# A change to a kernel

A Trainium2 kernel in raw Bass. Each change is traced through the code before it is run; then its result is given, and at the end why.

## The inputs

From the reference program:

~~~python
D_MODEL = 1024
BATCH = 1
SEQ = 512
DEPTH = 1
GRID_W = 64
CTX_LEN = 256
N_HEADS = 8
QK_NOPE_DIM = 128
ROPE_DIM = 64
V_HEAD_DIM = 128
QK_HEAD_DIM = QK_NOPE_DIM + ROPE_DIM
Q_LORA_RANK = 256
KV_LORA_RANK = 128
ROPE_BASE = 10000.0
ATTN_SCALE = QK_HEAD_DIM ** -0.5
Q_BLOCK = 128
POOL_WINDOWS = (2, 4, 8, 16)
POOL_GROUPS = 4
POOL_WIDTH = D_MODEL
POOL_GROUP_DIM = POOL_WIDTH // POOL_GROUPS
N_BRANCHES = 2
KV_IN = KV_LORA_RANK + ROPE_DIM
Q_OFF = KV_IN
POOL_OFF = Q_OFF + Q_LORA_RANK
GATE_OFF = POOL_OFF + POOL_WIDTH
IN_WIDTH = GATE_OFF + N_BRANCHES * D_MODEL
PEER_HEADS = 8
N_KEYS = 128
N_EXPERTS = N_KEYS * N_KEYS
PEER_QDIM = 256
PEER_HALF = PEER_QDIM // 2
PEER_TOPK = 16
TOKEN_CHUNK = 128
EPS = 1e-6
kernel_name = "hybrid_mla_pool_peer_dit_block"
_drawn_inputs = setup_inputs
def setup_inputs(seed: int = 0) -> dict:
    key = jax.random.key(seed)
    ks = jax.random.split(key, 22)
    f32 = jnp.float32
    def nrm(k, shape, scale):
        return jax.random.normal(k, shape, f32) * scale
    def gain(k, shape):
        return 1.0 + 0.1 * jax.random.normal(k, shape, f32)
    return {
        "x": nrm(ks[0], (BATCH, SEQ, D_MODEL), 1.0),
        "c": nrm(ks[1], (BATCH, D_MODEL), 1.0),
        "ctx": nrm(ks[2], (BATCH, CTX_LEN, D_MODEL), 1.0),
        "c_ctx": nrm(ks[3], (D_MODEL,), 1.0),
        "w_ada": nrm(ks[4], (DEPTH, D_MODEL, 6 * D_MODEL), 0.5 * D_MODEL ** -0.5),
        "b_ada": nrm(ks[5], (DEPTH, 6 * D_MODEL), 0.01),
        "g_mix_pre": gain(ks[6], (DEPTH, D_MODEL)),
        "g_mix_post": gain(ks[7], (DEPTH, D_MODEL)),
        "g_ffn_pre": gain(ks[8], (DEPTH, D_MODEL)),
        "g_ffn_post": gain(ks[9], (DEPTH, D_MODEL)),
        "w_in": nrm(ks[10], (DEPTH, D_MODEL, IN_WIDTH), D_MODEL ** -0.5),
        "g_q_lora": gain(ks[11], (DEPTH, Q_LORA_RANK)),
        "w_uq": nrm(ks[12], (DEPTH, Q_LORA_RANK, N_HEADS * QK_HEAD_DIM), Q_LORA_RANK ** -0.5),
        "g_kv_lora": gain(ks[13], (DEPTH, KV_LORA_RANK)),
        "w_ukv": nrm(ks[14], (DEPTH, KV_LORA_RANK, N_HEADS * (QK_NOPE_DIM + V_HEAD_DIM)), KV_LORA_RANK ** -0.5),
        "w_pool": nrm(ks[15], (DEPTH, POOL_GROUPS, POOL_GROUP_DIM, POOL_GROUP_DIM), POOL_GROUP_DIM ** -0.5),
        "pool_scale": gain(ks[16], (DEPTH, POOL_WIDTH)),
        "w_out": nrm(ks[17], (DEPTH, D_MODEL, D_MODEL), D_MODEL ** -0.5),
        "peer_wq": nrm(ks[18], (DEPTH, D_MODEL, PEER_HEADS * PEER_QDIM), D_MODEL ** -0.5),
        "peer_keys": nrm(ks[19], (DEPTH, 2, N_KEYS, PEER_HALF), PEER_HALF ** -0.5),
        "peer_u": nrm(ks[20], (DEPTH, N_EXPERTS, D_MODEL), D_MODEL ** -0.5),
        "peer_v": nrm(ks[21], (DEPTH, N_EXPERTS, D_MODEL), D_MODEL ** -0.5),
    }
def setup_inputs(seed=0):
    import zlib
    import numpy as np
    out = dict(_drawn_inputs(seed))
    spreads = {}
    factors = {'g_q_lora': 3.154}
    for name, (base, spread) in spreads.items():
        noise = np.random.default_rng([zlib.crc32(name.encode()), seed]).standard_normal(out[name].shape)
        drawn = base * np.exp(spread * noise) if base else spread * noise
        out[name] = __import__('jax').numpy.asarray(drawn.astype(out[name].dtype))
    for name, factor in factors.items():
        out[name] = (out[name] * factor).astype(out[name].dtype)
    return out
~~~

## The kernel

This version passes the check below. Parts that the changes do not touch are left out, as marked.

~~~python
import concourse.bass as bass
from concourse import mybir
from contextlib import ExitStack
F32 = mybir.dt.float32
F32R = mybir.dt.float32r
U32 = mybir.dt.uint32
ALU = mybir.AluOpType
ACT = mybir.ActivationFunctionType
AX = mybir.AxisListType
P = 128
D = 1024
KC = D // P
T = 512
TT = T // P
C = 256
CT = C // P
KEYS = T + C
H = 8
KT = KEYS // P
# ... lines 20 to 23 left out
PH = 8
NK = 128
TOPK = 16
EPS = 1e-6
JT = 128
G_TOK = 8
G_BLK = 64
G_FIRST = 44
G_STEPS = G_BLK // G_TOK
G_PIECE = NK // G_STEPS
ADA_W = 256
ADA_PE = 2 * D // ADA_W
# ... lines 36 to 38 left out
R_WPOOL = 28
R_WOUT = R_WPOOL + 2
R_WQ = R_WOUT + KC
R_U = R_WQ + 2 * PH
# ... lines 43 to 54 left out
        self.eng, self.sem, self.n = eng, sem, 0
# ... lines 56 to 60 left out
    def link(self, ins):
        self.add(ins)
        self.sync()
def build(nc, a, out):
    ctx = ExitStack()
    with ctx:
        arena_bytes = nc.sbuf_bytes_remaining // 64 * 64
        ctx.enter_context(nc.sbuf_tensor("arena", [P, arena_bytes // 4], F32))
# ... lines 69 to 81 left out
        sb = Region(0)
        ident = sb("ident", [P, P])
        ones = sb("ones", [P, P])
# ... lines 85 to 89 left out
        modf = sb("modf", [P, 4 * KC])
        a_mix = sb("a_mix", [P, KC, 2])
        a_ffn = sb("a_ffn", [P, KC])
# ... lines 93 to 98 left out
        rs = sb("rs", [P, 8])
# ... lines 100 to 103 left out
        g_row = sb("g_row", [P, 2, D])
        x_sb = sb("x_sb", [P, TT, D])
# ... lines 106 to 108 left out
        ht_hi = sb("ht_hi", [P, KC, T], F32R)
        ht_lo = sb("ht_lo", [P, KC, T], F32R)
        S = sb.at
        over = Region(S - 2 * 4 * KC * T)
        ada_h = [over(f"ada_h{b}", [P, KC, ADA_W]) for b in range(4)]
        sb = Region(S)
# ... lines 115 to 124 left out
        diag = Region(sb.at)("diag", [P, 2, D])
# ... lines 126 to 141 left out
        gates = sb("gates", [P, 2 * KC, T])
        over = Region(sb.at - 4 * 2 * KC * T)
        xn = over("xn", [P, TT + CT, D])
        ctx_sb = over("ctx_sb", [P, CT, D])
# ... lines 146 to 148 left out
        sb = Region(S)
# ... lines 150 to 162 left out
        v_hi = sb("v_hi", [P, KT, P], F32R)
# ... lines 164 to 172 left out
        assert sb.at <= KV_AT, (sb.at, KV_AT)
        sb = Region(S)
# ... lines 175 to 181 stand in the diff
        q_lo = [sb(f"q_lo{b}", [P, T], F32R) for b in range(2)]
        keys_raw = sb("keys_raw", [P, 2, NK])
        keys_hi = sb("keys_hi", [P, 2, NK], F32R)
        keys_lo = sb("keys_lo", [P, 2, NK], F32R)
        sb = Region(S + 4 * TT * 2 * PH * NK + 4 * 4 * T + 3 * 4 * 2 * NK)
# ... lines 187 to 213 left out
        sb = Region(S)
# ... lines 215 to 219 left out
        sb = Region(KEEP_END)
# ... lines 221 to 223 left out
        sb = Region(S)
# ... lines 225 to 229 left out
        ps = ctx.enter_context(nc.psum_tensor("ps", [P, 8, 512], F32))
        def bank(n, w=512):
            return ps[:, n, 0:w]
        def banks2(n, w):
            return ps[:, n:n + 2, :].rearrange("p a b -> p (a b)")[:, 0:w]
        def col(name, n=0):
            at = COL_AT[name] + n
            return cols[:, at:at + 1]
        gh_d = nc.dram_tensor("gelu_scratch", [JT, P, T], F32).ap()
        g_d = nc.dram_tensor("gate_scratch", [T // G_BLK, P, NK, G_BLK], F32).ap()
        def sem(name):
            return ctx.enter_context(nc.semaphore(name))
        cond_in, crow_in, const_in, x_in, keys_in = map(sem, ("cond_in", "crow_in", "const_in", "x_in", "keys_in"))
        ring_in = [sem(f"ring_in{b}") for b in range(2)]
        ring_hi, ring_lo, ring_used = sem("ring_hi"), sem("ring_lo"), sem("ring_used")
# ... lines 245 to 257 left out
        pooled_ready, pooled_hi, pooled_lo, pmix_used = map(
            sem, ("pooled_ready", "pooled_hi", "pooled_lo", "pmix_used"))
        diag_ready, rows_done, rows_ready = sem("diag_ready"), sem("rows_done"), sem("rows_ready")
        wqk_in, wv_in, wqk_hi_s, wqk_lo_s, wv_hi_s, wv_lo_s = map(
            sem, ("wqk_in", "wv_in", "wqk_hi_s", "wqk_lo_s", "wv_hi_s", "wv_lo_s"))
        pj_done, pj_hi, pj_free = sem("pj_done"), sem("pj_hi"), sem("pj_free")
        qr_rotated = sem("qr_rotated")
        s_done, max_ready, exp_ready, prob_ready = map(sem, ("s_done", "max_ready", "exp_ready", "prob_ready"))
        pt_turned, pt_hi_s, pt_lo_s = sem("pt_turned"), sem("pt_hi_s"), sem("pt_lo_s")
# ... lines 267 to 273 stand in the diff
        gh_stored = [sem(f"gh_stored{b}") for b in range(2)]
        g_stored = [sem(f"g_stored{b}") for b in range(2)]
        logits_ready, exp_all, sel_ready, sel_turned = map(sem, ("logits_ready", "exp_all", "sel_ready", "sel_turned"))
        kt_ready, eqj_ready, oh_ready, oh_lo_ready, g_built, g_lo_ready, g_copied = map(
            sem, ("kt_ready", "eqj_ready", "oh_ready", "oh_lo_ready", "g_built", "g_lo_ready", "g_copied"))
        def g_parts():
# ... lines 280 to 286 stand in the diff
                                       ("wq", R_WQ, 2 * PH), ("u", R_U, JT), ("v", R_V, JT)):
                if first <= t0 and t0 + n <= first + count:
                    return a[name], t0 - first
            raise AssertionError(t0)
        @block.sync
        def _(sp):
# ... lines 293 to 296 left out
            def ring_at(t):
                src, off = ring_src(t, 1)
                ring(t, off, src, t % 2, first=t < 2)
            def ada_row_load(c, b):
                if isinstance(c, int) and c < 2:
                    sp.wait_ge(mod_done, c + 1)
                else:
# ... lines 304 to 313 stand in the diff
                for b in range(2):
                    ring(2 * i + 2 + b, 2 * i + 2 + b, a["w_in"], b)
            ring_at(R_GATES)
            ring_at(R_GATES + 1)
            with sp.Fori(0, 7) as i:
# ... lines 319 to 346 left out
            def u_step(half, b):
                j = 2 * half + b
                ring(R_U + 2 + j, j + 2, a["u"], b)
                store_gelu(j, b)
# ... lines 351 to 353 left out
            def g_store(blk, piece, bb):
                sp.wait_ge(g_copied, (blk + 1) * G_STEPS)
                ns = bass.ds(G_PIECE * piece, G_PIECE)
                sp.dma_start(g_d[bass.ds(blk, 1), :, ns, :].rearrange("o p n t -> (o p) n t"),
                             g_blk[bb][:, ns, :]).then_inc(g_stored[bb], 16)
            with sp.Fori(0, T // G_BLK // 2) as q:
                for bb in range(2):
                    with sp.Fori(0, G_STEPS // 2) as i:
# ... lines 362 to 368 stand in the diff
                sp.wait_ge(g_stored[b], 16 * T // G_BLK // 2 * G_STEPS)
                sp.wait_ge(gh_stored[b], 16 * 2)
# ... lines 371 to 378 stand in the diff
            store_gelu(JT - 1, 1)
            for b in range(2):
                sp.wait_ge(gh_stored[b], 16 * JT // 2)
            with sp.Fori(0, JT // 4 - 1) as i:
                for q in range(2):
# ... lines 384 to 386 left out
                    sp.wait_ge(a_ready, 4 * i + 2 * q + 2)
                    pair_load(2 * i + q + 2, q)
# ... lines 389 to 395 stand in the diff
        def _(pool):
            def lo(t, b):
                pool.wait_ge(ring_hi, t + 1)
                nc.gpsimd.tensor_tensor(w_lo[b][:, :], w_raw[b][:, :], w_hi[b][:, :].bitcast(F32),
                                        ALU.subtract).then_inc(ring_lo, 1)
            def head_lo(h):
                pool.wait_ge(wqk_hi_s, h + 1)
                nc.gpsimd.tensor_tensor(wqk_lo[:, :], wqk_raw[:, :], wqk_hi[:, :].bitcast(F32),
                                        ALU.subtract).then_inc(wqk_lo_s, 1)
                pool.wait_ge(wv_hi_s, h + 1)
# ... lines 406 to 411 stand in the diff
                nc.gpsimd.tensor_tensor(hc_lo[:, k, :], ctmp[k % 2][:, :], hc_hi[:, k, :].bitcast(F32),
# ... lines 413 to 427 stand in the diff
                pool.wait_ge(eqj_ready, u + 1)
                nc.gpsimd.tensor_tensor(oh_j[b][:, :, 1, :], eq_j[b][:, :, :],
                                        kt_glo[:, bass.ds(G_TOK * u, G_TOK)].unsqueeze(2).to_broadcast([P, G_TOK, NK]),
                                        ALU.mult).then_inc(oh_lo_ready, 1)
            onehot_lo(0, 0)
            onehot_lo(1, 1)
            with pool.Fori(1, T // G_TOK // 2) as i:
                for b in range(2):
                    lo(R_U + G_FIRST + 2 * i + b, b)
                    onehot_lo(2 * i + b, b)
# ... lines 438 to 443 stand in the diff
            def hi(half, b, first=False):
                act.wait_ge(ring_in[b], 16 * half + 16)
                if not first:
# ... lines 447 to 454 stand in the diff
            act.dma_start(iota[:, :], a["iota"]).then_inc(const_in, 16)
# ... lines 456 to 460 left out
            for n in range(TT + CT):
                src = x_sb[:, n, :] if n < TT else ctx_sb[:, n - TT, :]
                step.add(nc.scalar.activation(xn[:, n, :], src, ACT.Square, accum_out=ss[:, n:n + 1]))
            step.sync()
            act.wait_ge(const_in, 96)
            nc.scalar.activation(std[:, 0:6], ss[:, 0:6], ACT.Sqrt, scale=1.0 / D, bias=col("eps")).then_inc(xstd_ready, 1)
# ... lines 467 to 477 stand in the diff
                    if s and k == 0:
                        act.wait_ge(ct_ready, KC)
                    nc.scalar.activation(dst[:, k, :], xn_t[:, k, t0:t0 + n], ACT.Identity,
                                         scale=a_mix[:, k, s:s + 1], bias=modc[:, k, s:s + 1]).then_inc(ht_hi_ready, 1)
            hi(1, 0)
# ... lines 483 to 516 left out
            nc.scalar.activation(cqn_hi[:, :, :], cq[:, :, :], ACT.Copy).then_inc(split_hi, 1)
            def gate_tile(half, b):
                n = 2 * half + b
                act.wait_ge(ring_used, R_GATES + n + 1)
# ... lines 521 to 529 stand in the diff
                    act.wait_ge(pj_done, before)
                nc.scalar.activation(wqk_hi[:, :], wqk_raw[:, :], ACT.Copy).then_inc(wqk_hi_s, 1)
            def wv_split(h):
                act.wait_ge(wv_in, 16 * h + 16)
                nc.scalar.activation(wv_hi[:, :], wv_raw[:, :], ACT.Copy).then_inc(wv_hi_s, 1)
            def pj(n, dst, src):
                act.wait_ge(pj_done, n + 1)
                nc.scalar.activation(dst, src, ACT.Copy).then_inc(pj_hi, 1)
            def prob_exp(s, qt, first=False):
# ... lines 539 to 541 left out
                nc.scalar.activation(prob[qt % 2][:, :], banks2(2 * (qt % 2), KEYS), ACT.Exp, scale=SCALE,
                                     bias=nmax[:, qt:qt + 1], accum_out=rsum[:, qt:qt + 1]).then_inc(exp_ready, 1)
            def pt_hi_copy(s, qt):
                act.wait_ge(pt_turned, s + 1)
                nc.scalar.activation(pt_hi[:, :, qt * P:(qt + 1) * P], banks2(4, KEYS).rearrange("p (k q) -> p k q", q=P),
# ... lines 547 to 553 stand in the diff
                act.wait_ge(qr_rotated, h + 1)
                nc.scalar.activation(qr_hi[:, :], qr_f[:, :], ACT.Copy).then_inc(pj_hi, 1)
            def k_part(n):
                pj(n + 2, k_hi[:, 0:T], bank(7))
            def k_ctx_part(n):
                pj(n + 3, k_hi[:, T:KEYS], bank(6, C))
            def mrg_hi_copy(h):
                act.wait_ge(mrg_ready, h + 1)
                nc.scalar.activation(ht_hi[:, bass.ds(h, 1), :].rearrange("p o t -> p (o t)"), mrg[:, :],
                                     ACT.Copy).then_inc(pj_hi, 1)
            def head(h, n, head0=False, last=False):
                s = 4 * h
                if not last:
# ... lines 567 to 580 stand in the diff
                if not last:
                    qk_part(h + 1, n + 3)
                    k_part(n + 3)
                pt_hi_copy(s + 3, 3)
                if not last:
# ... lines 586 to 602 stand in the diff
            head(H - 1, 7 * (H - 1) + 3, last=True)
            mrg_hi_copy(H - 1)
            for k in range(KC):
                hi(R_WOUT // 2 + 1 + k // 2, k % 2)
            def y_std(tt):
                if tt < TT - 1:
                    act.wait_ge(y_done, tt + 1)
                else:
                    act.wait_ge(ring_used, R_WQ)
                step.link(nc.scalar.activation(junk[:, :], banks2(2 * tt, D), ACT.Square, accum_out=ss[:, tt:tt + 1]))
# ... lines 613 to 619 stand in the diff
            y_std(0)
            for tt in range(1, TT):
                y_std(tt)
                xm_std(tt - 1)
# ... lines 624 to 630 stand in the diff
            nc.scalar.activation(keys_hi[:, :, :], keys_raw[:, :, :], ACT.Copy).then_inc(keys_hi_s, 1)
            def route(half, b, first=False):
                m = 2 * half + b
                act.wait_ge(ring_used, R_WQ + m + 1)
# ... lines 635 to 692 left out
        def _(dve):
            step = Steps(dve, dve_step)
# ... lines 695 to 697 left out
            for n in range(TT + CT):
                src = x_sb[:, n, :] if n < TT else ctx_sb[:, n - TT, :]
# ... lines 700 to 713 left out
            for k in range(KC):
# ... lines 715 to 717 left out
                v.tensor_scalar(htmp[k % 2][:, :], xn_t[:, k, 0:T], a_mix[:, k, 0:1], modc[:, k, 0:1],
                                ALU.mult, ALU.add).then_inc(htmp_ready, 1)
                v.tensor_scalar(ctmp[k % 2][:, :], xn_t[:, k, T:KEYS], a_mix[:, k, 1:2], modc[:, k, 1:2],
                                ALU.mult, ALU.add).then_inc(htmp_ready, 1)
                dve.wait_ge(htmp_ready, 2 * k + 1)
# ... lines 723 to 731 stand in the diff
            dve.wait_ge(kvq_copied, 3)
            v.tensor_tensor(sq[:, 0:KEYS], ckv[:, :], ckv[:, :], ALU.mult)
            v.tensor_tensor(sq[:, KEYS:KEYS + 2 * T], cq.rearrange("p a t -> p (a t)"), cq.rearrange("p a t -> p (a t)"),
                            ALU.mult).then_inc(sq_ready, 1)
# ... lines 736 to 788 left out
            for n, (m0, name) in enumerate(((0, "g_mix_post"), (3 * KC, "g_ffn_post"))):
                g = cols[:, COL_AT[name]:COL_AT[name] + KC]
                step.add(v.tensor_tensor(gcol[:, n, :], modf[:, m0:m0 + KC], g, ALU.mult))
            step.sync()
            for n in range(2):
# ... lines 794 to 803 stand in the diff
            rot_q = rot[:, 0:T]
            def row_max(s, qt, cnt):
                dve.wait_ge(s_done, s + 1)
                cnt.link(v.tensor_reduce(rowmax[:, qt:qt + 1], banks2(2 * (qt % 2), KEYS), AX.X, ALU.max))
                v.tensor_scalar(nmax[:, qt:qt + 1], rowmax[:, qt:qt + 1], -SCALE, None, ALU.mult).then_inc(max_ready, 1)
            def norm_rows(s, qt, cnt):
                dve.wait_ge(exp_ready, s + 1)
                cnt.link(v.reciprocal(rinv[:, qt:qt + 1], rsum[:, qt:qt + 1]))
                v.tensor_scalar(prob[qt % 2][:, :], prob[qt % 2][:, :], rinv[:, qt:qt + 1], None,
                                ALU.mult).then_inc(prob_ready, 1)
            def pt_lo_part(s, qt):
                dve.wait_ge(pt_hi_s, s + 1)
# ... lines 816 to 833 stand in the diff
                s = 4 * h
                row_max(s, 0, cnt)
                row_max(s + 1, 1, cnt)
# ... lines 837 to 851 stand in the diff
                    pj_lo(n + 5, k_lo[:, 0:T], bank(7), k_hi[:, 0:T])
# ... lines 853 to 865 stand in the diff
            with dve.Fori(1, H - 1) as h:
                cnt = Steps(dve, dve_step)
                cnt.n = h * PER_HEAD + (n0 - PER_HEAD)
# ... lines 869 to 881 stand in the diff
                v.tensor_scalar(xm_n[:, tt, :], x_sb[:, tt, :], rs2[:, tt:tt + 1], None, ALU.mult).then_inc(xmn_ready, 1)
            dve.wait_ge(rows_ready, 2)
            mid(0)
            for tt in range(1, TT):
                mid(tt)
# ... lines 887 to 895 stand in the diff
                dve.wait_ge(q_hi_s, m + 1)
                v.tensor_tensor(q_lo[b][:, :], bank(b), q_hi[b][:, :].bitcast(F32), ALU.subtract).then_inc(q_lo_s, 1)
            with dve.Fori(0, PH) as i:
# ... lines 899 to 1023 left out
            with dve.Fori(1, JT // 4) as i:
                for n in range(4):
                    weigh(4 * i + n, i, n % 2, n // 2)
# ... lines 1027 to 1034 stand in the diff
            mm = nc.tensor.matmul
            def mod(c):
                pe.wait_ge(ada_in[c], 16)
                for k in range(KC):
                    ins = mm(ps[0:2, c // 2, (c % 2) * ADA_W:(c % 2 + 1) * ADA_W], silu[:, k, :], ada_pe[c][:, k, :],
                             start=(k == 0), stop=(k == KC - 1))
                ins.then_inc(mod_done, 1)
# ... lines 1042 to 1051 stand in the diff
                return ins
            pe.wait_ge(silu_ready, 1)
# ... lines 1054 to 1057 left out
            for k in range(KC):
                for s, (t0, tn) in enumerate(((0, TT), (TT, CT))):
                    if k >= 2:
                        pe.wait_ge((xt_ready, ct_ready)[s], k - 1)
                    for n in range(tn):
                        ins = nc.tensor.transpose(ps[:, 4 + 2 * (k % 2) + s, n * P:(n + 1) * P],
# ... lines 1064 to 1068 left out
            for m in range(2 * KC):
                if m % 4 == 0:
                    pe.wait_ge(mod_copied, m // 4 + 1)
                ins = nc.tensor.transpose(ps[:, 4, 2 * m:2 * m + 2], mod_row[:, m * P:(m + 1) * P], ident[0:2, 0:2])
            ins.then_inc(mod_turned, 1)
            for t in range(2):
                ring_wait(t)
                for k in range(KC):
                    ks = slice(k * P, (k + 1) * P)
                    for dst, hi_t, lo_t, ready in ((bank(2 * t), ht_hi, ht_lo, ht_lo_ready),
# ... lines 1079 to 1081 left out
                        for q, (w, m) in enumerate(((w_hi[t], hi_t), (w_hi[t], lo_t), (w_lo[t], hi_t))):
                            ins = mm(dst, w[:, ks], m[:, k, :], start=(k == 0 and q == 0), stop=(k == KC - 1 and q == 2))
# ... lines 1084 to 1141 left out
            def values(h, k0, kn, dst):
                pe.wait_ge(wv_lo_s, h + 1)
                for k in range(k0, k0 + kn):
                    ks = slice(k * P, (k + 1) * P)
                    ins = three(dst[:, (k - k0) * P:(k - k0 + 1) * P],
# ... lines 1147 to 1155 left out
            def keys(h):
                wk = slice(4 * P, 5 * P)
                pe.wait_ge(qr_rotated, h + 1)
                three(bank(7), [(wqk_hi[:, wk], wqk_lo[:, wk], kvn_hi[:, 0:T], kvn_lo[:, 0:T])]).then_inc(pj_done, 1)
            def keys_ctx(n):
                wk = slice(4 * P, 5 * P)
                pe.wait_ge(pj_free, n)
                three(bank(6, C), [(wqk_hi[:, wk], wqk_lo[:, wk], kvn_hi[:, T:KEYS], kvn_lo[:, T:KEYS])]).then_inc(pj_done, 1)
            def head(h, n, head0=False, last=False):
# ... lines 1165 to 1180 left out
                if not last:
                    queries(h + 1, n)
                    keys(h + 1)
# ... lines 1184 to 1193 stand in the diff
                if m % 4 == 0:
                    ring_wait(t)
# ... lines 1196 to 1200 left out
                for k in range(2):
                    at = (g % 2) * 512 + k * 256 + half * P
                    for w, x in ((w_hi[b], ht_hi), (w_hi[b], ht_lo), (w_lo[b], ht_hi)):
                        ins = mm(bank(m % 6), w[:, at:at + P], x[:, 2 * g + k, :], start=(q == 0), stop=(q == 5))
# ... lines 1205 to 1221 stand in the diff
            head(H - 1, 7 * (H - 1) + 3, last=True)
            pe.wait_ge(pt_lo_s, 4 * H)
            three(bank(6), [(v_hi[:, k, :], v_lo[:, k, :], pt_hi[:, k, :], pt_lo[:, k, :])
                            for k in range(KT)]).then_inc(pj_done, 1)
            def rows(b, sh, sl, start, stop, done=None):
                for tt in range(TT):
                    ts = slice(tt * P, (tt + 1) * P)
                    for q, (s_, w_) in enumerate(((sh, w_hi[b]), (sh, w_lo[b]), (sl, w_hi[b]))):
                        for dh in range(2):
                            ins = mm(bank(2 * tt + dh), s_[:, ts], w_[:, dh * 512:(dh + 1) * 512],
# ... lines 1232 to 1235 left out
            pe.wait_ge(pj_free, 7 * H)
            for k in range(KC):
                t = R_WOUT + k
                ring_wait(t)
                last = k == KC - 1
# ... lines 1241 to 1257 stand in the diff
                    pe.wait_ge(sc_copied, m - 1)
                for tt in range(TT):
                    ts = slice(tt * P, (tt + 1) * P)
                    ins = three(ps[:, 2 + b, tt * P:(tt + 1) * P],
# ... lines 1262 to 1282 left out
            def gate_matrices(u, b, first=False):
# ... lines 1284 to 1287 left out
                for q in range(G_TOK):
                    ins = mm(ps[:, q // 2, (q % 2) * 2 * NK:(q % 2 + 1) * 2 * NK], oh_i[b][:, q, :],
# ... lines 1290 to 1405 left out
~~~

## The check

Each version is built for the chip and then run in the instruction-level simulator with its race detector on. The run must end, and the outputs must be finite and agree with the reference within bounds. A version can fail by a data race, a semaphore race, a deadlock, NaN or inf, wrong values, a read of memory that it has not written, or a refusal by the build. The simulator fills memory that was never written with NaN and refuses most reads of bytes that still belong to an earlier tile. The race detector takes semaphore waits and drains, with what follows from them, as order. Queue order serves between TensorE's matmuls and transposes, except in the row-tile case below; on another engine it does not order a compute instruction's write after an earlier compute instruction's read, whatever the distance. It also counts as data races, when nothing orders them, two engines on one PSUM bank and 32-partition quadrant, reads included; two matmuls from different row tiles of one tiling mode into one bank and quadrant; and two Pool instructions in which different Q7 cores both read or both write the same 16 partitions, the cores being counted from each operand's start partition. A wait on an engine's compute instruction covers its earlier compute instructions. Most reads of SBUF or PSUM bytes last written under another tensor's name are refused, padding included.

## Change 1, to the kernel above

~~~diff
--- before.py
+++ after.py
@@ -175,7 +175,7 @@
         s_sb = sb("s_sb", [P, TT, 2 * PH, NK])
         xm_n = sb("xm_n", [P, TT, D])
         ytmp = [sb(f"ytmp{b}", [P, D]) for b in range(2)]
-        ftmp = [sb(f"ftmp{b}", [P, T]) for b in range(2)]
+        ftmp = [sb(f"ftmp{b}", [P, T]) for b in range(4)]
         junk = sb("junk", [P, D])
         sb = Region(S + 4 * TT * 2 * PH * NK)
         q_hi = [sb(f"q_hi{b}", [P, T], F32R) for b in range(2)]
@@ -267,7 +267,8 @@
         mrg_ready = sem("mrg_ready")
         y_done, ystd_ready, xmid_ready, xmstd_ready, xmn_ready = map(
             sem, ("y_done", "ystd_ready", "xmid_ready", "xmstd_ready", "xmn_ready"))
-        hf_turned, hf_hi_ready, hf_lo_ready = sem("hf_turned"), sem("hf_hi_ready"), sem("hf_lo_ready")
+        hf_turned, hf_hi_ready, hf_lo_even, hf_lo_odd, ytmp_ready, xmid_even, ftmp_ready = map(
+            sem, ("hf_turned", "hf_hi_ready", "hf_lo_even", "hf_lo_odd", "ytmp_ready", "xmid_even", "ftmp_ready"))
         keys_hi_s, keys_lo_s = sem("keys_hi_s"), sem("keys_lo_s")
         q_hi_s, q_lo_s, sc_done, sc_copied = map(sem, ("q_hi_s", "q_lo_s", "sc_done", "sc_copied"))
         gelu_done = sem("gelu_done")
@@ -280,7 +281,8 @@
             return ps[:, 0:4, :].rearrange("p a x -> p (a x)").rearrange("p (t s n) -> p t s n", s=2, n=NK)
         pair_in = [sem(f"pair_in{b}") for b in range(2)]
         a_ready, a_hi_s, a_lo_s = sem("a_ready"), sem("a_hi_s"), sem("a_lo_s")
-        o_done, ostd_ready, out_ready, out_stored = map(sem, ("o_done", "ostd_ready", "out_ready", "out_stored"))
+        o_done, ostd_ready, otmp_ready, out_even, out_ready, out_stored = map(
+            sem, ("o_done", "ostd_ready", "otmp_ready", "out_even", "out_ready", "out_stored"))
         block = ctx.enter_context(nc.Block())
         def ring_src(t0, n):
             for name, first, count in (("w_in", R_IN, 28), ("w_pool", R_WPOOL, 2), ("w_out", R_WOUT, KC),
@@ -304,10 +306,13 @@
                     sp.wait_ge(modf_done, 2 * c - 2)
                 sp.dma_start(ada[b].rearrange("p k n -> p (k n)"),
                              a["w_ada_r"][bass.ds(c, 1)].rearrange("o p n -> (o p) n")).then_inc(ada_in[b], 16)
+            sp.dma_start(x_sb[:, :, :], a["x"].rearrange("(a p) d -> p a d", p=P)).then_inc(x_in, 16)
+            sp.dma_start(ctx_sb[:, :, :], a["ctx"].rearrange("(a p) d -> p a d", p=P)).then_inc(x_in, 16)
             for c in range(ADA_PE):
                 sp.dma_start(ada_pe[c].rearrange("p k n -> p (k n)"), a["w_ada_c"][c]).then_inc(ada_in[c], 16)
-            ring_at(0)
-            ring_at(1)
+                if c == ADA_PE - 3:
+                    ring_at(0)
+                    ring_at(1)
             ada_row_load(0, 0)
             ada_row_load(1, 1)
             with sp.Fori(0, R_GATES // 2 - 1) as i:
@@ -362,7 +367,7 @@
                         for b in range(2):
                             u_step((G_FIRST + G_STEPS) // 2 + (2 * q + bb) * (G_STEPS // 2) + i, b)
                             g_store(2 * q + bb, 2 * i + b, bb)
-            with sp.Fori((G_FIRST + G_STEPS + T // G_TOK) // 2, JT // 2 - 1) as i:
+            with sp.Fori((G_FIRST + G_STEPS + T // G_TOK) // 2, JT // 2 - 3) as i:
                 u_step(i, 0)
                 u_step(i, 1)
             for b in range(2):
@@ -371,8 +376,10 @@
             def pair_load(p, b):
                 sp.dma_start(gh_in[b][:, :, :], gh_d[bass.ds(2 * p, 2)].rearrange("j p t -> p j t")).then_inc(pair_in[b], 16)
                 sp.dma_start(g_in[b][:, :, :, :], g_d[:, :, bass.ds(2 * p, 2), :].rearrange("k p j t -> p k j t")).then_inc(pair_in[b], 16)
-            pair_load(0, 0)
-            pair_load(1, 1)
+            for p in range(2):
+                pair_load(p, p)
+                for b in range(2):
+                    u_step(JT // 2 - 3 + p, b)
             ring_at(R_V)
             store_gelu(JT - 2, 0)
             ring_at(R_V + 1)
@@ -389,7 +396,7 @@
             ring_at(R_END - 2)
             ring_at(R_END - 1)
             for tt in range(TT):
-                sp.wait_ge(out_ready, tt + 1)
+                sp.wait_ge(out_even if tt % 2 == 0 else out_ready, tt // 2 + 1)
                 sp.dma_start(out[tt * P:(tt + 1) * P, :], x_sb[:, tt, :]).then_inc(out_stored, 16)
             sp.wait_ge(out_stored, 16 * TT)
         @block.gpsimd
@@ -406,6 +413,8 @@
                 nc.gpsimd.tensor_tensor(wv_lo[:, :], wv_raw[:, :], wv_hi[:, :].bitcast(F32),
                                         ALU.subtract).then_inc(wv_lo_s, 1)
             nc.gpsimd.memset(ones[:, :], 1.0).then_inc(ones_ready, 1)
+            lo(0, 0)
+            lo(1, 1)
             for k in range(KC):
                 pool.wait_ge(htmp_ready, 2 * k + 2)
                 pool.wait_ge(ht_hi_ready, 2 * k + 2)
@@ -413,15 +422,28 @@
                                         ALU.subtract).then_inc(hc_lo_ready, 1)
             nc.gpsimd.memset(poolx[:, :, 0:PAD], 0.0)
             nc.gpsimd.memset(poolx[:, :, PAD + T:], 0.0).then_inc(pads_ready, 1)
-            with pool.Fori(0, R_WOUT // 2) as i:
+            with pool.Fori(1, R_WPOOL // 2) as i:
                 lo(2 * i, 0)
                 lo(2 * i + 1, 1)
+            lo(R_WPOOL, 0)
             head_lo(0)
+            lo(R_WPOOL + 1, 1)
             lo(R_WOUT, 0)
             lo(R_WOUT + 1, 1)
             with pool.Fori(1, H) as h:
                 head_lo(h)
-            with pool.Fori(R_WOUT // 2 + 1, (R_U + G_FIRST) // 2 + 1) as i:
+            with pool.Fori(R_WOUT // 2 + 1, R_WQ // 2 + 1) as i:
+                lo(2 * i, 0)
+                lo(2 * i + 1, 1)
+            for tt in range(0, TT, 2):
+                pool.wait_ge(ytmp_ready, tt + 1)
+                nc.gpsimd.tensor_tensor(x_sb[:, tt, :], x_sb[:, tt, :], ytmp[0][:, :], ALU.add).then_inc(xmid_even, 1)
+            for k in range(1, KC, 2):
+                pool.wait_ge(ftmp_ready, k + 1)
+                pool.wait_ge(hf_hi_ready, k + 1)
+                nc.gpsimd.tensor_tensor(ht_lo[:, k, :], ftmp[k % 4][:, :], ht_hi[:, k, :].bitcast(F32),
+                                        ALU.subtract).then_inc(hf_lo_odd, 1)
+            with pool.Fori(R_WQ // 2 + 1, (R_U + G_FIRST) // 2 + 1) as i:
                 lo(2 * i, 0)
                 lo(2 * i + 1, 1)
             def onehot_lo(u, b):
@@ -438,6 +460,9 @@
             with pool.Fori((R_U + G_FIRST + T // G_TOK) // 2, R_END // 2) as i:
                 lo(2 * i, 0)
                 lo(2 * i + 1, 1)
+            for tt in range(0, TT, 2):
+                pool.wait_ge(otmp_ready, tt // 2 + 1)
+                nc.gpsimd.tensor_tensor(x_sb[:, tt, :], x_sb[:, tt, :], ytmp[0][:, :], ALU.add).then_inc(out_even, 1)
         @block.scalar
         def _(act):
             step = Steps(act, act_step)
@@ -447,8 +472,6 @@
                     act.wait_ge(ring_used, 2 * half + b - 1)
                 nc.scalar.activation(w_hi[b][:, :], w_raw[b][:, :], ACT.Copy).then_inc(ring_hi, 1)
             act.dma_start(cond[:, :, :], a["cond"]).then_inc(cond_in, 16)
-            act.dma_start(x_sb[:, :, :], a["x"].rearrange("(a p) d -> p a d", p=P)).then_inc(x_in, 16)
-            act.dma_start(ctx_sb[:, :, :], a["ctx"].rearrange("(a p) d -> p a d", p=P)).then_inc(x_in, 16)
             act.dma_start(cols[:, :], a["cols"]).then_inc(const_in, 16)
             act.dma_start(ident[:, :], a["ident"]).then_inc(const_in, 16)
             act.dma_start(fold[:, :], a["fold"]).then_inc(const_in, 16)
@@ -467,11 +490,11 @@
             for k in range(KC):
                 act.wait_ge(x_turned, 2 * k + 1)
                 nc.scalar.activation(xn_t[:, k, 0:T], bank(4 + 2 * (k % 2)), ACT.Copy).then_inc(xt_ready, 1)
+            hi(0, 0, True)
+            hi(0, 1, True)
             for n in range(4):
                 act.wait_ge(mod_done, 2 * n + 2)
                 nc.scalar.activation(mod_row[:, n * 512:(n + 1) * 512], ps[0:2, n, :], ACT.Copy).then_inc(mod_copied, 1)
-            hi(0, 0, True)
-            hi(0, 1, True)
             act.wait_ge(amix_ready, 2)
             for k in range(KC):
                 for s, (t0, n, dst) in enumerate(((0, T, ht_hi), (T, C, hc_hi))):
@@ -521,9 +544,10 @@
                 nc.scalar.activation(gates[:, bass.ds(n, 1), :].rearrange("p o t -> p (o t)"),
                                      bank(b), ACT.Sigmoid).then_inc(tile_copied, 1)
                 hi(R_GATES // 2 + 1 + half, b)
-            with act.Fori(0, 8) as i:
+            with act.Fori(0, 7) as i:
                 gate_tile(i, 0)
                 gate_tile(i, 1)
+            gate_tile(7, 0)
             def wqk_split(h, before=None):
                 act.wait_ge(wqk_in, 16 * h + 16)
                 if before is not None:
@@ -547,7 +571,7 @@
                                      ACT.Copy).then_inc(pt_hi_s, 1)
             def gate_rows(n):
                 act.wait_ge(rows_done, n + 1)
-                nc.scalar.activation(g_row[:, n, :], banks2(4 * (1 - n), D), ACT.Copy).then_inc(rows_ready, 1)
+                nc.scalar.activation(g_row[:, n, :], banks2(2 + 2 * n, D), ACT.Copy).then_inc(rows_ready, 1)
             def qk_part(h, n):
                 act.wait_ge(pj_done, n + 2)
                 nc.scalar.activation(qn_hi[:, :], bank(6), ACT.Copy).then_inc(pj_hi, 1)
@@ -567,14 +591,14 @@
                     wqk_split(h + 1, 4 if head0 else n)
                 prob_exp(s, 0, head0)
                 prob_exp(s + 1, 1, head0)
+                pt_hi_copy(s, 0)
                 if not head0:
                     mrg_hi_copy(h - 1)
-                pt_hi_copy(s, 0)
                 prob_exp(s + 2, 2)
                 pj(n + 1, v_hi[:, 0:4, :], bank(7).rearrange("p (k v) -> p k v", v=P))
                 pt_hi_copy(s + 1, 1)
+                pj(n + 2, v_hi[:, 4:6, :], bank(6, C).rearrange("p (k v) -> p k v", v=P))
                 prob_exp(s + 3, 3)
-                pj(n + 2, v_hi[:, 4:6, :], bank(6, C).rearrange("p (k v) -> p k v", v=P))
                 if not last:
                     wv_split(h + 1)
                 pt_hi_copy(s + 2, 2)
@@ -586,17 +610,22 @@
                     k_ctx_part(n + 3)
             wqk_split(0)
             wv_split(0)
-            for g in range(4):
+            gate_tile(7, 1)
+            def pooled_split(g):
                 act.wait_ge(pooled_ready, g + 1)
                 nc.scalar.activation(ht_hi[:, 2 * g:2 * g + 2, :], poolx[:, 2 * g:2 * g + 2, PAD:PAD + T],
                                      ACT.Copy).then_inc(pooled_hi, 1)
+            pooled_split(0)
+            gate_rows(0)
+            pooled_split(1)
+            gate_rows(1)
             qk_part(0, 0)
-            hi(R_WOUT // 2, 0)
-            gate_rows(0)
+            pooled_split(2)
+            pooled_split(3)
             k_part(0)
             k_ctx_part(0)
+            hi(R_WOUT // 2, 0)
             hi(R_WOUT // 2, 1)
-            gate_rows(1)
             head(0, 3, head0=True)
             with act.Fori(1, H - 1) as h:
                 head(h, 7 * h + 3)
@@ -613,7 +642,7 @@
                 nc.scalar.activation(std[:, tt:tt + 1], ss[:, tt:tt + 1], ACT.Sqrt, scale=1.0 / D,
                                      bias=col("eps")).then_inc(ystd_ready, 1)
             def xm_std(tt):
-                act.wait_ge(xmid_ready, tt + 1)
+                act.wait_ge(xmid_even if tt % 2 == 0 else xmid_ready, tt // 2 + 1)
                 step.link(nc.scalar.activation(junk[:, :], x_sb[:, tt, :], ACT.Square, accum_out=ss2[:, tt:tt + 1]))
                 nc.scalar.activation(std2[:, tt:tt + 1], ss2[:, tt:tt + 1], ACT.Sqrt, scale=1.0 / D,
                                      bias=col("eps")).then_inc(xmstd_ready, 1)
@@ -624,7 +653,7 @@
             xm_std(TT - 1)
             for k in range(KC):
                 act.wait_ge(hf_turned, k + 1)
-                nc.scalar.activation(ht_hi[:, k, :], bank(k % 4), ACT.Identity, scale=a_ffn[:, k:k + 1],
+                nc.scalar.activation(ht_hi[:, k, :], bank(k), ACT.Identity, scale=a_ffn[:, k:k + 1],
                                      bias=modf[:, KC + k:KC + k + 1]).then_inc(hf_hi_ready, 1)
             act.dma_start(keys_raw[:, :, :], a["keys"]).then_inc(keys_in, 16)
             act.wait_ge(keys_in, 16)
@@ -723,9 +752,6 @@
                 dve.wait_ge(ht_hi_ready, 2 * k + 1)
                 v.tensor_tensor(ht_lo[:, k, :], htmp[k % 2][:, :], ht_hi[:, k, :].bitcast(F32),
                                 ALU.subtract).then_inc(ht_lo_ready, 1)
-            def turned_lo(dst, src, scale, shift, tmp, hi_view):
-                step.link(v.tensor_scalar(tmp, src, scale, shift, ALU.mult, ALU.add))
-                return v.tensor_tensor(dst, tmp, hi_view.bitcast(F32), ALU.subtract)
             dve.wait_ge(ring_used, 2)
             v.tensor_tensor(krt[:, 0:T], bank(2), rot[:, 0:T], ALU.mult)
             v.tensor_tensor(krt[:, T:KEYS], bank(3, C), rot[:, T:KEYS], ALU.mult).then_inc(krt_ready, 1)
@@ -794,10 +820,14 @@
                 for k in range(KC):
                     v.tensor_scalar(diag[:, n, k * P:(k + 1) * P], ident[:, :], gcol[:, n, k:k + 1], None,
                                     ALU.mult).then_inc(diag_ready, 1)
-            for g in range(4):
+            def pooled_part(g):
                 dve.wait_ge(pooled_hi, g + 1)
                 v.tensor_tensor(ht_lo[:, 2 * g:2 * g + 2, :], poolx[:, 2 * g:2 * g + 2, PAD:PAD + T],
                                 ht_hi[:, 2 * g:2 * g + 2, :].bitcast(F32), ALU.subtract).then_inc(pooled_lo, 1)
+            def pooled_mix(m):
+                dve.wait_ge(ring_used, R_WPOOL + m // 4 + 1)
+                v.scalar_tensor_tensor(out=gates[:, KC + m, :], in0=bank(m % 6), scalar=col("pool_scale", m),
+                                       in1=gates[:, KC + m, :], op0=ALU.mult, op1=ALU.mult).then_inc(pmix_used, 1)
             def pj_lo(n, dst, src, hi_view):
                 dve.wait_ge(pj_hi, n + 1)
                 v.tensor_tensor(dst, src, hi_view.bitcast(F32), ALU.subtract).then_inc(pj_free, 1)
@@ -816,18 +846,20 @@
                 q = slice(qt * P, (qt + 1) * P)
                 v.tensor_tensor(pt_lo[:, :, q], banks2(4, KEYS).rearrange("p (k q) -> p k q", q=P),
                                 pt_hi[:, :, q].bitcast(F32), ALU.subtract).then_inc(pt_lo_s, 1)
-            def merge(h, n, cnt):
+            def merge_gated(h, n, cnt):
                 dve.wait_ge(pj_done, n + 1)
                 cnt.link(v.tensor_tensor(mrg[:, :], bank(6), gates[:, bass.ds(h, 1), :].rearrange("p o t -> p (o t)"), ALU.mult))
                 v.tensor_tensor(mrg[:, :], mrg[:, :], gates[:, bass.ds(KC + h, 1), :].rearrange("p o t -> p (o t)"),
                                 ALU.add).then_inc(mrg_ready, 1)
+            def merge_lo(h, n):
                 dve.wait_ge(pj_hi, n + 1)
                 v.tensor_tensor(ht_lo[:, bass.ds(h, 1), :].rearrange("p o t -> p (o t)"), mrg[:, :],
                                 ht_hi[:, bass.ds(h, 1), :].rearrange("p o t -> p (o t)").bitcast(F32),
                                 ALU.subtract).then_inc(pj_free, 1)
-            def qk(h, n):
+            def rotate(h, n):
                 dve.wait_ge(pj_done, n + 1)
                 v.tensor_tensor(qr_f[:, :], bank(7), rot_q, ALU.mult).then_inc(qr_rotated, 1)
+            def qk(h, n):
                 pj_lo(n, qn_lo[:, :], bank(6), qn_hi[:, :])
                 pj_lo(n + 1, qr_lo[:, :], qr_f[:, :], qr_hi[:, :])
             def head(h, n, cnt, head0=False, last=False):
@@ -837,15 +869,19 @@
                 norm_rows(s, 0, cnt)
                 norm_rows(s + 1, 1, cnt)
                 if not head0:
-                    merge(h - 1, n, cnt)
+                    merge_gated(h - 1, n, cnt)
                 pt_lo_part(s, 0)
                 row_max(s + 2, 2, cnt)
+                if not head0:
+                    merge_lo(h - 1, n)
                 pj_lo(n + 1, v_lo[:, 0:4, :], bank(7).rearrange("p (k v) -> p k v", v=P), v_hi[:, 0:4, :])
+                norm_rows(s + 2, 2, cnt)
                 pt_lo_part(s + 1, 1)
-                norm_rows(s + 2, 2, cnt)
                 row_max(s + 3, 3, cnt)
                 pj_lo(n + 2, v_lo[:, 4:6, :], bank(6, C).rearrange("p (k v) -> p k v", v=P), v_hi[:, 4:6, :])
                 pt_lo_part(s + 2, 2)
+                if not last:
+                    rotate(h + 1, n + 3)
                 norm_rows(s + 3, 3, cnt)
                 if not last:
                     qk(h + 1, n + 3)
@@ -853,13 +889,18 @@
                 pt_lo_part(s + 3, 3)
                 if not last:
                     pj_lo(n + 6, k_lo[:, T:KEYS], bank(6, C), k_hi[:, T:KEYS])
+            pooled_part(0)
+            pooled_part(1)
+            rotate(0, 0)
             qk(0, 0)
-            for m in range(KC):
-                dve.wait_ge(ring_used, R_WPOOL + m // 4 + 1)
-                v.scalar_tensor_tensor(out=gates[:, KC + m, :], in0=bank(m % 6), scalar=col("pool_scale", m),
-                                       in1=gates[:, KC + m, :], op0=ALU.mult, op1=ALU.mult).then_inc(pmix_used, 1)
+            pooled_part(2)
+            pooled_part(3)
             pj_lo(2, k_lo[:, 0:T], bank(7), k_hi[:, 0:T])
+            for m in range(4):
+                pooled_mix(m)
             pj_lo(3, k_lo[:, T:KEYS], bank(6, C), k_hi[:, T:KEYS])
+            for m in range(4, KC):
+                pooled_mix(m)
             head(0, 3, step, head0=True)
             PER_HEAD = 9
             n0 = step.n
@@ -869,13 +910,19 @@
                 head(h, 7 * h + 3, cnt)
             step.n = n0 + (H - 2) * PER_HEAD
             head(H - 1, 7 * (H - 1) + 3, step, last=True)
-            merge(H - 1, 7 * H + 3 - 4, step)
+            merge_gated(H - 1, 7 * H - 1, step)
+            merge_lo(H - 1, 7 * H - 1)
             def mid(tt):
                 dve.wait_ge(ystd_ready, tt + 1)
                 step.link(v.reciprocal(rs[:, tt:tt + 1], std[:, tt:tt + 1]))
-                step.link(v.scalar_tensor_tensor(out=ytmp[tt % 2][:, :], in0=banks2(2 * tt, D), scalar=rs[:, tt:tt + 1],
-                                                 in1=g_row[:, 0, :], op0=ALU.mult, op1=ALU.mult))
-                v.tensor_tensor(x_sb[:, tt, :], x_sb[:, tt, :], ytmp[tt % 2][:, :], ALU.add).then_inc(xmid_ready, 1)
+                if tt >= 2:
+                    dve.wait_ge(xmid_even if tt % 2 == 0 else xmid_ready, tt // 2)
+                v.scalar_tensor_tensor(out=ytmp[tt % 2][:, :], in0=banks2(2 * tt, D), scalar=rs[:, tt:tt + 1],
+                                       in1=g_row[:, 0, :], op0=ALU.mult, op1=ALU.mult).then_inc(ytmp_ready, 1)
+                if tt % 2 == 1:
+                    dve.wait_ge(ytmp_ready, tt + 1)
+                if tt % 2 == 1:
+                    v.tensor_tensor(x_sb[:, tt, :], x_sb[:, tt, :], ytmp[tt % 2][:, :], ALU.add).then_inc(xmid_ready, 1)
             def mid_norm(tt):
                 dve.wait_ge(xmstd_ready, tt + 1)
                 step.link(v.reciprocal(rs2[:, tt:tt + 1], std2[:, tt:tt + 1]))
@@ -887,9 +934,16 @@
                 mid_norm(tt - 1)
             mid_norm(TT - 1)
             for k in range(KC):
-                dve.wait_ge(hf_hi_ready, k + 1)
-                turned_lo(ht_lo[:, k, :], bank(k % 4), a_ffn[:, k:k + 1], modf[:, KC + k:KC + k + 1],
-                          ftmp[k % 2][:, :], ht_hi[:, k, :]).then_inc(hf_lo_ready, 1)
+                dve.wait_ge(hf_turned, k + 1)
+                if k >= 4:
+                    dve.wait_ge(hf_lo_odd if k % 2 else hf_lo_even, (k - 4) // 2 + 1)
+                v.tensor_scalar(ftmp[k % 4][:, :], bank(k), a_ffn[:, k:k + 1], modf[:, KC + k:KC + k + 1],
+                                ALU.mult, ALU.add).then_inc(ftmp_ready, 1)
+                if k % 2 == 0:
+                    dve.wait_ge(ftmp_ready, k + 1)
+                    dve.wait_ge(hf_hi_ready, k + 1)
+                    v.tensor_tensor(ht_lo[:, k, :], ftmp[k % 4][:, :], ht_hi[:, k, :].bitcast(F32),
+                                    ALU.subtract).then_inc(hf_lo_even, 1)
             dve.wait_ge(keys_hi_s, 1)
             v.tensor_tensor(keys_lo[:, :, :], keys_raw[:, :, :], keys_hi[:, :, :].bitcast(F32), ALU.subtract).then_inc(keys_lo_s, 1)
             def q_part(m, b):
@@ -1027,8 +1081,14 @@
             for tt in range(TT):
                 dve.wait_ge(ostd_ready, tt + 1)
                 step.link(v.reciprocal(rs[:, tt:tt + 1], std[:, tt:tt + 1]))
-                step.link(v.scalar_tensor_tensor(out=ytmp[tt % 2][:, :], in0=banks2(2 * tt, D), scalar=rs[:, tt:tt + 1],
-                                                 in1=g_row[:, 1, :], op0=ALU.mult, op1=ALU.mult))
+                if tt == 2:
+                    dve.wait_ge(out_even, 1)
+                ins = v.scalar_tensor_tensor(out=ytmp[tt % 2][:, :], in0=banks2(2 * tt, D), scalar=rs[:, tt:tt + 1],
+                                             in1=g_row[:, 1, :], op0=ALU.mult, op1=ALU.mult)
+                if tt % 2 == 0:
+                    ins.then_inc(otmp_ready, 1)
+                    continue
+                step.link(ins)
                 v.tensor_tensor(x_sb[:, tt, :], x_sb[:, tt, :], ytmp[tt % 2][:, :], ALU.add).then_inc(out_ready, 1)
         @block.tensor
         def _(pe):
@@ -1042,10 +1102,12 @@
             def ring_wait(t):
                 pe.wait_ge(ring_hi, t + 1)
                 pe.wait_ge(ring_lo, t + 1)
-            def project(b, dst, hi_t, lo_t, n):
+            def project(b, dst, hi_t, lo_t, n, fresh=False):
                 q = 0
                 for k in range(KC):
                     ks = slice(k * P, (k + 1) * P)
+                    if fresh:
+                        pe.wait_ge(hf_lo_odd if k % 2 else hf_lo_even, k // 2 + 1)
                     for w, m in ((w_hi[b], hi_t), (w_hi[b], lo_t), (w_lo[b], hi_t)):
                         ins = mm(dst, w[:, ks], m[:, k, :], start=(q == 0), stop=(q == 3 * KC - 1))
                         q += 1
@@ -1184,10 +1246,15 @@
                 turn(s + 3, 3)
                 if not last:
                     keys_ctx(n + 4)
+            for n in range(2):
+                pe.wait_ge(diag_ready, (n + 1) * KC)
+                for q in range(2):
+                    ins = mm(bank(2 + 2 * n + q), ones[:, :], diag[:, n, q * 512:(q + 1) * 512], start=True, stop=True)
+                ins.then_inc(rows_done, 1)
             pe.wait_ge(split_lo, 3)
             queries(0)
             pe.wait_ge(tile_copied, 24)
-            for m in range(KC):
+            def pooled_branch(m):
                 g, half = m // 2, m % 2
                 t = R_WPOOL + g // 2
                 b = t % 2
@@ -1205,17 +1272,16 @@
                         q += 1
                 if m % 4 == 3:
                     ins.then_inc(ring_used, 1)
-            pe.wait_ge(pmix_used, 6)
-            for n in range(2):
-                if n == 1:
-                    pe.wait_ge(pmix_used, KC)
-                for q in range(2):
-                    ins = mm(bank(4 * (1 - n) + q), ones[:, :], diag[:, n, q * 512:(q + 1) * 512], start=True, stop=True)
-                ins.then_inc(rows_done, 1)
-                if n == 0:
-                    keys(0)
-                    keys_ctx(1)
+            pooled_branch(0)
+            pooled_branch(1)
+            keys(0)
             pe.wait_ge(rows_ready, 2)
+            pooled_branch(2)
+            pooled_branch(3)
+            keys_ctx(1)
+            for m in range(4, KC):
+                pooled_branch(m)
+            pe.wait_ge(pmix_used, KC)
             head(0, 3, head0=True)
             with pe.Fori(1, H - 1) as h:
                 head(h, 7 * h + 3)
@@ -1241,17 +1307,14 @@
                 rows(t % 2, ht_hi[:, k, :], ht_lo[:, k, :], k == 0, last, y_done if last else None)
             pe.wait_ge(xmn_ready, TT)
             for k in range(KC):
-                if k >= 4:
-                    pe.wait_ge(hf_lo_ready, k - 3)
                 for tt in range(TT):
-                    ins = nc.tensor.transpose(ps[:, k % 4, tt * P:(tt + 1) * P], xm_n[:, tt, k * P:(k + 1) * P], ident[:, :])
+                    ins = nc.tensor.transpose(ps[:, k, tt * P:(tt + 1) * P], xm_n[:, tt, k * P:(k + 1) * P], ident[:, :])
                 ins.then_inc(hf_turned, 1)
-            pe.wait_ge(hf_lo_ready, KC)
             def q_tile(m, b, first=False):
                 ring_wait(R_WQ + m)
                 if not first:
                     pe.wait_ge(q_lo_s, m - 1)
-                project(b, bank(b), ht_hi, ht_lo, T).then_inc(ring_used, 1)
+                project(b, bank(b), ht_hi, ht_lo, T, fresh=first and m == 0).then_inc(ring_used, 1)
             def score_tile(m, b, first=False):
                 pe.wait_ge(q_lo_s, m + 1)
                 if not first:
~~~

### Trace

1. The hunks, in order.
- 175: `ftmp` grows from 2 to 4 buffers; `junk` moves up.
- 267, 280: new semaphores `hf_lo_even`, `hf_lo_odd`, `ytmp_ready`, `xmid_even`, `ftmp_ready`, `otmp_ready`, `out_even`; `hf_lo_ready` is removed.
- 304, 447: the `x_sb` and `ctx_sb` loads move from ACT to SP; `ring_at(0)`, `ring_at(1)` are issued after `ada_pe[5]`.
- 362, 371: the `u_step` loop ends two trips earlier; those trips follow `pair_load(p, p)`.
- 389: output stores wait on `out_even` or `out_ready`.
- 406, 413: Pool's `lo` calls are regrouped; Pool gains the even `x_sb` adds and the odd `ht_lo` subtractions.
- 438: Pool does the even final adds.
- 467: `hi(0, b)` moves before the `mod_row` copies.
- 521, 586: `gate_tile(7, b)` leaves the loop; pooled splits and `gate_rows` are interleaved.
- 547: `gate_rows` reads banks 2,3 and 4,5.
- 567: ACT's order inside `head`.
- 613, 624: `xm_std` waits by parity; the `ht_hi` copy reads `bank(k)`.
- 723: `turned_lo` is removed.
- 794 to 853: DVE helpers are split (`merge_gated`, `merge_lo`, `rotate`) and reordered.
- 869, 887, 1027: `mid`, the `hf` loop and the final loop on DVE are rewritten.
- 1042, 1241: `project(fresh=...)`; transposes go to `ps[:, k]`; two PE waits are removed.
- 1184, 1205: row matmuls move before `queries(0)`; pooled branches are interleaved.

2. Space for `ftmp`. Two more buffers of 512 × 4 bytes add 4096 bytes per partition in a region that starts at `S`. The arena total cannot be formed from the printed lines, and the users of other regions over those bytes are mostly left out. Nothing follows from it.

3. SP hunks. `x_in` still receives 2 × 16. `ADA_PE` = 2048 / 256 = 8, so the ring loads come after c = 5, with `first=True`. The `u_step` loop runs from (44 + 8 + 64) / 2 = 58 to 60; trips 61 and 62 follow the pair loads, so the set of trips is unchanged. Pair 0 reads `gh_d[0:2]` and pair 1 `gh_d[2:4]`. The waits before them stand at lines 369 and 370. `g_stored` counts are untouched. The counts agree.

4. Pool's ring sequence. `lo` runs for 0, 1, then 2 to 27, 28, 29, 30, 31. With `R_WQ` = 38 the next loop takes i = 16 to 19, tiles 32 to 39, and the one after it starts at i = 20, tile 40. Every tile occurs once and in order, so `ring_lo` keeps its meaning. Can tiles 38 and 39 block the `x_sb` adds? ACT's `hi(R_WOUT // 2 + 1 + k // 2, k % 2)` for k = 6, 7 produces them before `y_std(0)`, needing `ring_used` 37 and 38, which come from the `rows` loop. No cycle arises.

5. Row matmuls into banks 2 to 5. They wait only on `diag_ready`. Some of the earlier readers of those banks lie in left-out lines, so this is not decided. ACT reads banks 2,3 after `rows_done` 1 while PE writes 4,5: different banks. PE rewrites bank 2 in `pooled_branch(2)` only after `pe.wait_ge(rows_ready, 2)`, which covers both copies.

6. Start-up order for a cycle. PE `pooled_branch(0)`, `(1)` need g = 0; DVE `pooled_part(0)` needs only `pooled_split(0)`. `keys(0)` needs `qr_rotated` 1, from `rotate(0, 0)` after `pj_done` 1. ACT `qk_part(0, 0)` needs `pj_done` 2 and `qr_rotated` 1, both available. The waits inside `queries` and lines 1196 to 1200 are left out. The printed waits form no cycle.

7. `rotate(h + 1, n + 3)` reads bank 7 after `pj_done` n + 4; `keys` rewrites bank 7 after `qr_rotated` h + 1, as printed. `merge_gated` reads bank 6, and `merge_lo` keeps its place in the `pj_free` count, before `pj_lo(n + 1)`. Links per head: four `row_max`, four `norm_rows`, one merge make 9, equal to `PER_HEAD`. 7H + 3 − 4 = 7H − 1 = 55. Consistent.

8. `mid`. tt = 0 writes `ytmp[0]`, `ytmp_ready` 1; Pool adds, `xmid_even` 1. tt = 1 waits `ytmp_ready` 2, adds, `xmid_ready` 1. tt = 2 waits `xmid_even` 1 before rewriting `ytmp[0]`; Pool waits `ytmp_ready` 3. tt = 3 waits `xmid_ready` 1. `xm_std(tt)` waits tt // 2 + 1 on the matching semaphore, and `mid_norm` follows it through `xmstd_ready`. Pool's operands are all SBUF. This part is ordered.

9. The `hf` loop, PSUM side. PE writes `ps[:, k, ...]` and increments `hf_turned` to k + 1. ACT:
`act.wait_ge(hf_turned, k + 1)`, then an activation reading `bank(k)` on 128 partitions, incrementing `hf_hi_ready`.
DVE before the change began with `dve.wait_ge(hf_hi_ready, k + 1)`, so its read of the bank followed ACT's. DVE now begins with `dve.wait_ge(hf_turned, k + 1)` and then `v.tensor_scalar(ftmp[k % 4][:, :], bank(k), ...)`.
Is ACT's read of bank k ordered with DVE's read of bank k?
- k = 0: DVE has waited for `hf_turned` 1 and earlier `xmstd_ready` 4, which precedes ACT's bank read. `dve.wait_ge(hf_hi_ready, 1)` comes only after the `tensor_scalar`. ACT waits on nothing from this loop. Unordered.
- k = 1: DVE has seen `hf_hi_ready` 1, which covers bank 0 only.
- k = 4: DVE has seen `hf_hi_ready` 3 and `hf_lo_even` 1. Bank 4 needs 5.
- k = 7: `hf_lo_odd` 2 implies `hf_hi_ready` 4, and k = 6 gave 7. Bank 7 needs 8.
On every trip both engines are released by the same increment and read the same bank in all four quadrants. The Trainium skill, "PSUM — Partial Sum Buffer", states that a ScalarE read and a VectorE read on one bank and quadrant collide, reads against reads included. The check counts this as a data race, and the gap exists on every schedule.

10. The `hf` loop, remaining parts. `ftmp[k % 4]` reuse: k = 4 waits `hf_lo_even` 1 (k = 0), k = 5 `hf_lo_odd` 1 (k = 1), k = 7 `hf_lo_odd` 2 (k = 3). Right. PE's removed wait for k ≥ 4 is not needed with eight banks; `xmn_ready` 4 follows every `mid` read of them. `q_tile(0, 0)` writes bank 0 after `hf_lo_even` 1, which follows both readers of bank 0; bank 1 follows all eight fresh waits in PE's queue.

11. Final loop. tt = 0 gives `otmp_ready` 1, Pool `out_even` 1; tt = 2 waits `out_even` 1. tt = 3 rewrites `ytmp[1]` after the tt = 1 add, covered by the linked `reciprocal` waits. SP's values 1, 1, 2, 2 match.

12. Weighing. No printed line suggests a refusal by the build, and the counts and cycles checked close. Steps 2, 5 and 6 rest partly on left-out lines and give no finding. Step 9 is certain on every schedule: ACT and DVE both read bank 0 after `hf_turned` 1 with nothing between them. The run should stop there with a PSUM bank conflict reported as a data race.

Verdict before the run: it fails with a data race (chance of passing: 3 in 100).

### Result

The version failed with a data race.

~~~text
PsumBankConflict: PSUM bank conflict (core 0): Activation READ(ps) and the earlier DVE READ(ps) both use PSUM bank 0, partitions 0-31, and nothing orders them: the earlier instruction is DVE instruction #399 and engine Activation is only synchronized with DVE instructions through #398.
Prior Instruction I-2271 : DVE TensorScalarPtr wait:S[hf_turned]>=1 out=[dt.float32@ftmp0_144_set:[[512, 128], [1, 512]]] in=[dt.float32@ps_set:[[4096, 128], [1, 512]], dt.float32@a_ffn_58_set:[[8, 128], [1, 1]], dt.float32@modf_56_set+8:[[32, 128], [1, 1]]] op0=AluOpType.mult reverse0=False op1=AluOpType.add reverse1=False apply_transpose=False is_tensor_scalar_addr=False is_scalar_tensor_tensor=False is_tensor_tensor_scan=False negate_second_output=False  update:S[ftmp_ready]++1
Current Instruction I-1417 : ACT Activation wait:S[hf_turned]>=1 out=[dt.float32r@ht_hi_78_set:[[4096, 128], [1, 512]]] in=[dt.float32@ps_set:[[4096, 128], [1, 512]], dt.float32@modf_56_set+8:[[32, 128], [1, 1]], dt.float32@a_ffn_58_set:[[8, 128], [1, 1]], 0] func=ActivationFunctionType.Identity  update:S[hf_hi_ready]++1
~~~

## Trying a fix

Step 9 of the trace found this fault. The message shows its k = 0 case: DVE's `tensor_scalar` (#399) and ACT's Identity activation both wait only for `hf_turned` 1 and read bank 0. A repair can put DVE's read after ACT's, as before the change, on every trip.

~~~diff
--- before.py
+++ after.py
@@ -935,5 +935,5 @@
             mid_norm(TT - 1)
             for k in range(KC):
-                dve.wait_ge(hf_turned, k + 1)
+                dve.wait_ge(hf_hi_ready, k + 1)
                 if k >= 4:
                     dve.wait_ge(hf_lo_odd if k % 2 else hf_lo_even, (k - 4) // 2 + 1)
~~~

`hf_hi_ready` k + 1 is raised by ACT's activation on bank k, so DVE's read of that bank now follows it. ACT waits for nothing of this loop, so no cycle forms, and no count or space changes. The Pool split and the four `ftmp` buffers stay. The remaining risk is a fault hidden behind this one: the early `pair_load` calls and the reuse of the `ftmp` bytes later rest on left-out lines. Chance of passing: 78 in 100.

The patched version passed the check.

The run confirms that `dve.wait_ge(hf_hi_ready, k + 1)` at the head of the trip closes the fault for the check; the patched version was not run on a chip. The patch cures it. It gives up the overlap of the `tensor_scalar` with ScalarE's activation on the same bank, which the bank rule forbids anyway. The buffers and the Pool split stay. The second such wait, on even k, is now redundant and could go.

## Why change 1 failed

The deciding rule comes from the Trainium skill, "PSUM — Partial Sum Buffer": two engines on one bank and 32-partition quadrant collide, reads against reads included. Before the change, `dve.wait_ge(hf_hi_ready, k + 1)` opened each trip and kept VectorE's read behind ScalarE's.

A chip would be harmed too if the two reads overlap in time: by that page, overlapping readers raise `PSUM_COLLISION` and mostly get wrong data. Whether they overlap on silicon here was not tested.

The trace in hindsight. Step 9 decided it, with the right pair of engines, bank and trip, and its counts hold on recomputation.

Steps 2, 5 and 6 rested on left-out lines, and step 11 on the partly left-out `Steps` class. The patched version keeps the four `ftmp` buffers, the row matmuls into banks 2 to 5 and the start-up order, so those doubts are settled for the check: the space fits, and no race or cycle is reported there. The trace named no second fault, and the run showed none.

To carry over. When a change replaces one PSUM reader's wait on another reader with a wait on the TensorE producer, check whether ScalarE and VectorE are then released onto the same bank and quadrant by one increment. Two reads of one bank and quadrant by different engines need an order between them, and the wait that gives it must stand before the later of the two reads.
